# Attention softmax: normalising the probabilities before the transpose on two engines, with a row maximum taken in two parts

A Trainium2 kernel in raw Bass, reviewed for correctness before it was run.

## The reference

~~~python
import math
import jax
import jax.numpy as jnp
from jax import lax
import numpy as np
D_MODEL = 1024
BATCH = 1
SEQ = 512
DEPTH = 2
GRID_W = 64
CTX_LEN = 256
HEAD_DIM = 64
A_HEADS = 8
A_KV_HEADS = 2
B_HEADS = 8
WIN_R = 8
WIN_C = 16
C_HEADS = 4
C_DK = 128
C_DV = 128
CONV_K = 5
CHUNK = 64
Q_BLOCK = 128
D_FF = 4 * D_MODEL
N_BRANCH = 3
ROPE_BASE = 10000.0
EPS = 1e-6
A_Q = A_HEADS * HEAD_DIM
A_KV = A_KV_HEADS * HEAD_DIM
B_W = B_HEADS * HEAD_DIM
C_K = C_HEADS * C_DK
C_V = C_HEADS * C_DV
BRANCH_W = A_Q
IN_SPLITS = (A_Q, A_KV, A_KV, B_W, B_W, B_W, 2 * C_K + C_V, C_V, 2 * C_HEADS, 2 * C_HEADS, N_BRANCH * D_MODEL)
IN_OFFSETS = [int(o) for o in np.cumsum(IN_SPLITS)[:-1]]
N_IN = sum(IN_SPLITS)
F32 = jnp.float32
kernel_name = 'hybrid_dit_gqa_natten_gdelta'
def rms_norm(x, gain):
    xf = x.astype(F32)
    y = xf * lax.rsqrt(jnp.mean(xf * xf, axis=-1, keepdims=True) + EPS)
    return (y * gain.astype(F32)).astype(x.dtype)
def l2_norm(x):
    xf = x.astype(F32)
    return (xf * lax.rsqrt(jnp.sum(xf * xf, axis=-1, keepdims=True) + EPS)).astype(x.dtype)
def modulate(h, shift, scale):
    return h * (1 + scale) + shift
def heads(a, n):
    return a.reshape(*a.shape[:-1], n, a.shape[-1] // n)
def axial_rope(n_tok):
    t = jnp.arange(n_tok)
    row = (t // GRID_W).astype(F32)
    col = (t % GRID_W).astype(F32)
    axis_dim = HEAD_DIM // 2
    freqs = ROPE_BASE ** (-jnp.arange(0, axis_dim, 2, dtype=F32) / axis_dim)
    ang = jnp.concatenate([row[:, None] * freqs, col[:, None] * freqs], axis=-1)
    return jnp.cos(ang), jnp.sin(ang)
def apply_rope(x, cos, sin):
    xf = x.astype(F32).reshape(*x.shape[:-1], HEAD_DIM // 2, 2)
    x0, x1 = xf[..., 0], xf[..., 1]
    c, s = cos[:, None, :], sin[:, None, :]
    out = jnp.stack([x0 * c - x1 * s, x0 * s + x1 * c], axis=-1)
    return out.reshape(x.shape).astype(x.dtype)
def gqa_attend(q, k, v):
    s = jnp.einsum('bqhgd,bkhd->bhgqk', q, k).astype(F32) * (q.shape[-1] ** -0.5)
    p = jax.nn.softmax(s, axis=-1).astype(v.dtype)
    o = jnp.einsum('bhgqk,bkhd->bqhgd', p, v)
    return o.reshape(*o.shape[:2], -1)
def gqa_latent(q, k, v, kc, vc):
    B, S, H, dh = q.shape
    hkv = k.shape[2]
    k_all = jnp.concatenate([k, kc], axis=1)
    v_all = jnp.concatenate([v, vc], axis=1)
    qb = q.reshape(B, S // Q_BLOCK, Q_BLOCK, hkv, H // hkv, dh).swapaxes(0, 1)
    o = lax.map(lambda qi: gqa_attend(qi, k_all, v_all), qb)
    return o.swapaxes(0, 1).reshape(B, S, H * dh)
def neighbourhood_index(n_tok):
    rows = n_tok // GRID_W
    win_r = min(WIN_R, rows)
    t = jnp.arange(n_tok)
    r, col = t // GRID_W, t % GRID_W
    r0 = jnp.clip(r - win_r // 2, 0, rows - win_r)
    c0 = jnp.clip(col - WIN_C // 2, 0, GRID_W - WIN_C)
    kr = r0[:, None, None] + jnp.arange(win_r)[None, :, None]
    kcl = c0[:, None, None] + jnp.arange(WIN_C)[None, None, :]
    idx = (kr * GRID_W + kcl).reshape(n_tok, win_r * WIN_C)
    bidx = ((kr - r[:, None, None] + WIN_R - 1) * (2 * WIN_C - 1)
            + (kcl - col[:, None, None] + WIN_C - 1)).reshape(n_tok, win_r * WIN_C)
    return idx, bidx
def neighbourhood_latent(q, k, v, kc, vc, rpb):
    B, S, H, dh = q.shape
    idx, bidx = neighbourhood_index(S)
    nb = S // Q_BLOCK
    rpb_flat = rpb.reshape(H, -1)
    scale = dh ** -0.5
    def block(args):
        qi, ii, bi = args
        kg = jnp.take(k, ii, axis=1)
        vg = jnp.take(v, ii, axis=1)
        s_loc = jnp.einsum('bqhd,bqkhd->bhqk', qi, kg).astype(F32) * scale + rpb_flat[:, bi].astype(F32)[None]
        s_ctx = jnp.einsum('bqhd,bchd->bhqc', qi, kc).astype(F32) * scale
        p = jax.nn.softmax(jnp.concatenate([s_loc, s_ctx], axis=-1), axis=-1).astype(v.dtype)
        nk = ii.shape[-1]
        return (jnp.einsum('bhqk,bqkhd->bqhd', p[..., :nk], vg)
                + jnp.einsum('bhqc,bchd->bqhd', p[..., nk:], vc))
    qb = q.reshape(B, nb, Q_BLOCK, H, dh).swapaxes(0, 1)
    o = lax.map(block, (qb, idx.reshape(nb, Q_BLOCK, -1), bidx.reshape(nb, Q_BLOCK, -1)))
    return o.swapaxes(0, 1).reshape(B, S, H * dh)
def short_conv(x, w):
    y = lax.conv_general_dilated(x, w[:, None, :].astype(x.dtype), window_strides=(1,),
                                 padding=[(CONV_K // 2, CONV_K // 2)],
                                 dimension_numbers=('NWC', 'WIO', 'NWC'),
                                 feature_group_count=x.shape[-1])
    return jax.nn.silu(y)
def gdn_features(qkv, beta_raw, a_raw, conv_w, a_log, dt_bias):
    qkv = short_conv(qkv, conv_w)
    q, k, v = jnp.split(qkv, [C_K, 2 * C_K], axis=-1)
    q = l2_norm(heads(q, C_HEADS))
    k = l2_norm(heads(k, C_HEADS))
    v = heads(v, C_HEADS)
    beta = jax.nn.sigmoid(heads(beta_raw, 2).astype(F32))
    g = -jnp.exp(a_log.astype(F32)) * jax.nn.softplus(heads(a_raw, 2).astype(F32) + dt_bias.astype(F32))
    return q, k, v, beta, g
def gated_delta_chunked(q, k, v, beta, g, state0, with_output):
    B, T, H, dk = k.shape
    dv = v.shape[-1]
    n = T // CHUNK
    def chunks(a):
        a = a.astype(F32).reshape(B, n, CHUNK, H, *a.shape[3:])
        return jnp.moveaxis(a, 3, 2).swapaxes(0, 1)
    kc, vc, bc = chunks(k), chunks(v), chunks(beta)
    gc = jnp.cumsum(chunks(g), axis=-1)
    lower = jnp.tril(jnp.ones((CHUNK, CHUNK), dtype=bool))
    strict = jnp.tril(jnp.ones((CHUNK, CHUNK), dtype=bool), -1)
    decay = jnp.exp(jnp.where(lower, gc[..., :, None] - gc[..., None, :], -jnp.inf))
    kb = kc * bc[..., None]
    nil = jnp.where(strict, -jnp.einsum('nbhid,nbhjd->nbhij', kb, kc) * decay, 0.0)
    tinv = jnp.eye(CHUNK, dtype=F32) + nil
    power = nil
    for _ in range(int(math.log2(CHUNK)) - 1):
        power = power @ power
        tinv = tinv + tinv @ power
    w_v = tinv @ (vc * bc[..., None])
    k_cd = tinv @ (kb * jnp.exp(gc)[..., None])
    g_last = gc[..., -1]
    k_dec = kc * jnp.exp(g_last[..., None] - gc)[..., None]
    xs = (w_v, k_cd, k_dec, g_last)
    if with_output:
        qc = chunks(q) * (dk ** -0.5)
        xs = xs + (qc * jnp.exp(gc)[..., None], jnp.einsum('nbhid,nbhjd->nbhij', qc, kc) * decay)
    def step(state, inp):
        wv, kcd, kd, gl = inp[:4]
        v_new = wv - jnp.einsum('bhck,bhkv->bhcv', kcd, state)
        new_state = state * jnp.exp(gl)[..., None, None] + jnp.einsum('bhck,bhcv->bhkv', kd, v_new)
        if with_output:
            qd, aqk = inp[4:]
            o = jnp.einsum('bhck,bhkv->bhcv', qd, state) + jnp.einsum('bhij,bhjv->bhiv', aqk, v_new)
            return new_state, o
        return new_state, None
    state, outs = lax.scan(step, state0, xs)
    if not with_output:
        return None, state
    return outs.transpose(1, 0, 3, 2, 4).reshape(B, T, H, dv), state
def bidir_gated_delta(feat, cfeat, need_ctx):
    q, k, v, beta, g = feat
    cq, ck, cv, cbeta, cg = cfeat
    zero = jnp.zeros((k.shape[0], C_HEADS, C_DK, C_DV), F32)
    def flip(a):
        return jnp.flip(a, axis=1)
    oc_f, s_f = gated_delta_chunked(cq, ck, cv, cbeta[:, :, 0], cg[:, :, 0], zero, need_ctx)
    o_f, _ = gated_delta_chunked(q, k, v, beta[:, :, 0], g[:, :, 0], s_f, True)
    oc_r, s_r = gated_delta_chunked(flip(cq), flip(ck), flip(cv), flip(cbeta[:, :, 1]), flip(cg[:, :, 1]), zero, need_ctx)
    o_r, _ = gated_delta_chunked(flip(q), flip(k), flip(v), flip(beta[:, :, 1]), flip(g[:, :, 1]), s_r, True)
    o = o_f + flip(o_r)
    oc = oc_f + flip(oc_r) if need_ctx else None
    return o, oc
def gdn_output(o, z, o_norm):
    y = rms_norm(o, o_norm) * jax.nn.silu(heads(z, C_HEADS).astype(F32))
    return y.reshape(z.shape).astype(z.dtype)
def merge_branches(o_a, o_b, o_c, gate_raw, w_branch, w_out):
    br = jnp.einsum('btnc,ncd->btnd', jnp.stack([o_a, o_b, o_c], axis=-2), w_branch)
    gates = jax.nn.sigmoid(heads(gate_raw, N_BRANCH))
    return jnp.sum(gates * br, axis=-2) @ w_out
def sq_relu_mlp(h, w1, w2):
    return jnp.square(jax.nn.relu(h @ w1)) @ w2
def trunk_layer(x, xc, mod, mod_c, params, cos, sin, need_ctx):
    (norm_mix, w_in, q_norm_a, k_norm_a, rpb_b, conv_c, a_log_c, dt_bias_c, o_norm_c,
     w_branch, w_out, norm_ffn, w_ffn1, w_ffn2) = params
    sh_m, sc_m, gt_m, sh_f, sc_f, gt_f = jnp.split(mod, 6, axis=-1)
    csh_m, csc_m, cgt_m, csh_f, csc_f, cgt_f = jnp.split(mod_c, 6, axis=-1)
    h = modulate(rms_norm(x, norm_mix), sh_m, sc_m)
    hc = modulate(rms_norm(xc, norm_mix), csh_m, csc_m)
    (qa, ka, va, qb, kb, vb, qkv_c, z_c, beta_c, a_c, gate) = jnp.split(h @ w_in, IN_OFFSETS, axis=-1)
    (cqa, cka, cva, cqb, ckb, cvb, cqkv_c, cz_c, cbeta_c, ca_c, cgate) = jnp.split(hc @ w_in, IN_OFFSETS, axis=-1)
    qa = apply_rope(rms_norm(heads(qa, A_HEADS), q_norm_a), cos, sin)
    ka = apply_rope(rms_norm(heads(ka, A_KV_HEADS), k_norm_a), cos, sin)
    cka = rms_norm(heads(cka, A_KV_HEADS), k_norm_a)
    cva = heads(cva, A_KV_HEADS)
    o_a = gqa_latent(qa, ka, heads(va, A_KV_HEADS), cka, cva)
    ckb = heads(ckb, B_HEADS)
    cvb = heads(cvb, B_HEADS)
    o_b = neighbourhood_latent(heads(qb, B_HEADS), heads(kb, B_HEADS), heads(vb, B_HEADS), ckb, cvb, rpb_b)
    feat = gdn_features(qkv_c, beta_c, a_c, conv_c, a_log_c, dt_bias_c)
    cfeat = gdn_features(cqkv_c, cbeta_c, ca_c, conv_c, a_log_c, dt_bias_c)
    o_c, oc_c = bidir_gated_delta(feat, cfeat, need_ctx)
    o_c = gdn_output(o_c, z_c, o_norm_c)
    x = x + gt_m * merge_branches(o_a, o_b, o_c, gate, w_branch, w_out)
    x = x + gt_f * sq_relu_mlp(modulate(rms_norm(x, norm_ffn), sh_f, sc_f), w_ffn1, w_ffn2)
    if need_ctx:
        B, Lc = xc.shape[:2]
        cqa_h = rms_norm(heads(cqa, A_HEADS), q_norm_a).reshape(B, Lc, A_KV_HEADS, A_HEADS // A_KV_HEADS, HEAD_DIM)
        oc_a = gqa_attend(cqa_h, cka, cva)
        oc_b = gqa_attend(heads(cqb, B_HEADS)[:, :, :, None, :], ckb, cvb)
        oc_c = gdn_output(oc_c, cz_c, o_norm_c)
        xc = xc + cgt_m * merge_branches(oc_a, oc_b, oc_c, cgate, w_branch, w_out)
        xc = xc + cgt_f * sq_relu_mlp(modulate(rms_norm(xc, norm_ffn), csh_f, csc_f), w_ffn1, w_ffn2)
    return x, xc
def setup_inputs(seed: int = 0) -> dict:
    key = jax.random.key(seed)
    ks = jax.random.split(key, 24)
    def nrm(k, shape, scale):
        return scale * jax.random.normal(k, shape, F32)
    def gain(k, shape):
        return 1.0 + 0.02 * jax.random.normal(k, shape, F32)
    dt = jnp.exp(jax.random.uniform(ks[10], (DEPTH, 2, C_HEADS), F32, math.log(1e-3), math.log(1e-1)))
    return {
        'x': nrm(ks[0], (BATCH, SEQ, D_MODEL), 1.0),
        'c': nrm(ks[1], (BATCH, D_MODEL), 1.0),
        'ctx': nrm(ks[2], (BATCH, CTX_LEN, D_MODEL), 1.0),
        'c_ctx': nrm(ks[3], (D_MODEL,), 1.0),
        'w_mod': nrm(ks[4], (DEPTH, D_MODEL, 6 * D_MODEL), 0.5 * D_MODEL ** -0.5),
        'b_mod': nrm(ks[5], (DEPTH, 6 * D_MODEL), 0.01),
        'norm_mix': gain(ks[6], (DEPTH, D_MODEL)),
        'w_in': nrm(ks[7], (DEPTH, D_MODEL, N_IN), D_MODEL ** -0.5),
        'q_norm_a': gain(ks[8], (DEPTH, HEAD_DIM)),
        'k_norm_a': gain(ks[9], (DEPTH, HEAD_DIM)),
        'rpb_b': nrm(ks[11], (DEPTH, B_HEADS, 2 * WIN_R - 1, 2 * WIN_C - 1), 0.1),
        'conv_c': nrm(ks[12], (DEPTH, CONV_K, 2 * C_K + C_V), CONV_K ** -0.5),
        'a_log_c': jnp.log(jax.random.uniform(ks[13], (DEPTH, 2, C_HEADS), F32, 1.0, 16.0)),
        'dt_bias_c': dt + jnp.log(-jnp.expm1(-dt)),
        'o_norm_c': gain(ks[14], (DEPTH, C_DV)),
        'w_branch': nrm(ks[15], (DEPTH, N_BRANCH, BRANCH_W, D_MODEL), BRANCH_W ** -0.5),
        'w_out': nrm(ks[16], (DEPTH, D_MODEL, D_MODEL), D_MODEL ** -0.5),
        'norm_ffn': gain(ks[17], (DEPTH, D_MODEL)),
        'w_ffn1': nrm(ks[18], (DEPTH, D_MODEL, D_FF), D_MODEL ** -0.5),
        'w_ffn2': nrm(ks[19], (DEPTH, D_FF, D_MODEL), D_FF ** -0.5),
        'norm_final': gain(ks[20], (D_MODEL,)),
    }
def reference(x, c, ctx, c_ctx, w_mod, b_mod, norm_mix, w_in, q_norm_a, k_norm_a, rpb_b, conv_c,
              a_log_c, dt_bias_c, o_norm_c, w_branch, w_out, norm_ffn, w_ffn1, w_ffn2, norm_final):
    n_tok = x.shape[1]
    cos, sin = axial_rope(n_tok)
    xc = ctx
    for l in range(DEPTH):
        mod = (jax.nn.silu(c) @ w_mod[l] + b_mod[l])[:, None, :]
        mod_c = jax.nn.silu(c_ctx) @ w_mod[l] + b_mod[l]
        params = (norm_mix[l], w_in[l], q_norm_a[l], k_norm_a[l], rpb_b[l], conv_c[l], a_log_c[l],
                  dt_bias_c[l], o_norm_c[l], w_branch[l], w_out[l], norm_ffn[l], w_ffn1[l], w_ffn2[l])
        x, xc = trunk_layer(x, xc, mod, mod_c, params, cos, sin, l < DEPTH - 1)
    return rms_norm(x, norm_final)
_drawn_inputs = setup_inputs
def setup_inputs(seed=0):
    import zlib
    import numpy as np
    out = dict(_drawn_inputs(seed))
    spreads = {}
    factors = {'b_mod': 2.698,
     'norm_mix': 8.0,
     'q_norm_a': 8.0,
     'k_norm_a': 8.0,
     'rpb_b': 23.861,
     'o_norm_c': 8.0,
     'norm_ffn': 4.414,
     'norm_final': 8.768}
    for name, (base, spread) in spreads.items():
        noise = np.random.default_rng([zlib.crc32(name.encode()), seed]).standard_normal(out[name].shape)
        drawn = base * np.exp(spread * noise) if base else spread * noise
        out[name] = jnp.asarray(drawn.astype(out[name].dtype))
    for name, factor in factors.items():
        out[name] = (out[name] * factor).astype(out[name].dtype)
    return out
~~~

## The kernel before

This version passed the check below.

Parts that the change does not touch are left out, as marked.

~~~python
from contextlib import ExitStack
import numpy as np
import concourse.bass as bass
from concourse import mybir
F32 = mybir.dt.float32
F32R = mybir.dt.float32r
ALU = mybir.AluOpType
ACT = mybir.ActivationFunctionType
AX = mybir.AxisListType
P = 128
D = 1024
KC = D // P
LAT, CTX = 512, 256
TOK = LAT + CTX
TT, LT = TOK // P, LAT // P
DEPTH = 2
GRID_W, ROWS = 64, LAT // 64
HD = 64
A_H, A_KV, B_H, C_H = 8, 2, 8, 4
WIN_R, WIN_C = 8, 16
CONV = 5
FF = 4 * D
EPS = 1e-6
NEG = -1e30
SCALE = HD ** -0.5
O_QA, O_KA, O_VA, O_QB, O_KB, O_VB, O_QKV, O_Z, O_BETA, O_A, O_GATE = (
    int(v) for v in np.cumsum([0, 512, 128, 128, 512, 512, 512, 1536, 512, 8, 8]))
SLOT = KC * P
NRAW, NSPL = 3, 3
GF = 4
HALF = P // 2
ABREAST = 5
CUT = 496
LINE = 2048
C_ID, C_ONE, C_BLK, C_ROT, C_UI, C_LI, C_TRI, C_IDH, C_COS, C_SIN, C_MASK = (
    int(v) for v in np.cumsum([0, P, P, P, P, P, P, 4 * HALF, HALF, LAT, LAT]))
C_N = C_MASK + 3 * 32
R_BMOD, R_MIX, R_FFN, R_CONV, R_ONORM, R_QN, R_KN, R_FIN = 0, 48, 56, 64, 124, 125, 126, 127
def constants():
# ... lines 40 to 62 left out
    for pat, (q0, k0) in enumerate(((2, 1), (0, 0), (6, 4))):
        col = 8 * (q0 + half) + i % 8
        c0 = np.clip(col - WIN_C // 2, 0, GRID_W - WIN_C)
        kcol = np.repeat(8 * (k0 + np.arange(4)), 8) + np.tile(np.arange(8), 4)
# ... lines 67 to 69 left out
class Signal:
    def __init__(self, nc, ctx, name, book):
        self.sem = ctx.enter_context(nc.semaphore(name))
# ... lines 73 to 81 left out
def program(nc, a, out, x_store, skew, bias_rows, z_store, book):
    book["final"] = book.get("final", False)
    with ExitStack() as ctx:
        def sb(name, shape):
            return ctx.enter_context(nc.sbuf_tensor(name, shape, F32))
# ... lines 87 to 109 left out
        hh, hl = (ctx.enter_context(nc.sbuf_tensor(n, [P, KC, TOK], F32R)) for n in ("hh", "hl"))
# ... lines 111 to 121 left out
        R = sb("R", [P, RN])
# ... lines 123 to 129 left out
        PS = [ctx.enter_context(nc.psum_tensor(f"ps{i}", [P, 1024], F32)) for i in range(4)]
# ... lines 131 to 170 left out
        asq, arr = r(6144, TOK), r(6144 + TOK, TOK)
        rtmp = r(6144 + 2 * TOK, 2, LAT)
        qB, kB, vB = r(S0 + 5376, 4, TOK), r(S0 + 8448, 4, TOK), r(S0 + 11520, TT, 512)
        vS = r(S0 + 14592, 3, 512)
        vraw = r(S0 + 16128, 2, TOK)
        prob = {"A": [r(6144 + 2 * TOK * b, 2, TOK) for b in range(2)],
                "B": [r(S0 + at, 2, 512) for at in (3584, 17152)]}
        probT = {"A": r(S0 + 16128, 2, TT, P), "B": r(S0 + 16128, 2, 4, P)}
        ebias = r(S0, 4, 3, 256)
        eraw = r(S0 + 3072, 2, 8, 32)
        mT = r(S0, KC, TOK)
        mh, ml = (nc.alloc_sbuf_tensor_at(n, [P, KC, TOK], F32R, offset=r_at + 4 * o) for n, o in (("mh", 0), ("ml", S0)))
        gsig = r(S0 + 6144, 2, TOK)
        prow = sb("prow", [P, P])
        mrow = sb("mrow", [P, P])
        orec = mrow
        tiles = ([4, 5, 0, 1, 2, 3], [5, 4, 3, 2, 1, 0])
        masks = {k: cst[:, C_TRI + HALF * n:C_TRI + HALF * n + HALF] for n, k in enumerate(("UI", "LI", "US", "LS"))}
        ident_half = cst[:, C_IDH:C_IDH + HALF]
        NG = FF // P // GF
        b_steps = (((0,), (1, 2)), ((3,), (4,)), ((5,), (6, 7)), ((8,), (9,)), ((10,), (11,)))
        b_splits = ((2, 3, 4), (5, 6), (7, 8, 9), (10, 11), ())
        later_mods = ([(0, cb) for cb in range(4, 12)] + [(1, cb) for cb in range(4)], [(1, cb) for cb in range(4, 12)])
        mod_points = ([(-1, 2), (-1, 4)] + [(s, x) for s in range(TT - 1) for x in range(2)],
                      [(-1, 3)] + [(s, x) for s in range(TT - 1) for x in range(1 + s % 2)])
        mod_steps = [dict(zip(points, blocks)) for points, blocks in zip(mod_points, later_mods)]
        m_cum, m_strict, m_aq = ("UI", "LI"), ("LS", "US"), ("UI", "LI")
        def want_out(l, t):
            return l == 0 or t < LT
        def square_home(k):
            return sq_n[:, k // 6, :] if k in (0, 6) else ht[:, k % 3, :]
# ... lines 202 to 220 left out
        ps_full = [ctx.enter_context(nc.semaphore(f"ps_full{i}")) for i in range(4)]
        ps_free = [ctx.enter_context(nc.semaphore(f"ps_free{i}")) for i in range(4)]
        w_full = [ctx.enter_context(nc.semaphore(f"w_full{i}")) for i in range(NRAW)]
# ... lines 224 to 264 left out
        def att_pairs(l):
            return [(br, hp, t) for br in "AB" for hp in range(A_H // 2) for t in range(TT if l == 0 else LT)]
        def key_tiles(br, t):
            return 2 if t >= LT else (TT if br == "A" else 4)
        def score_ps(l, p):
# ... lines 270 to 274 left out
        w_in = a["w_in"]
        def cols(w, l, c0, n=P, r0=0, rn=KC):
            return w[l, r0 * P:(r0 + rn) * P, c0:c0 + n].rearrange("(k p) n -> p k n", p=P)
        c_order = [4, 5, 6, 7, 8, 9, 10, 11, 0, 1, 2, 3]
# ... lines 279 to 282 left out
        def plan():
            for l in range(DEPTH):
# ... lines 285 to 308 left out
                for g in range(FF // P // GF + 1):
# ... lines 310 to 312 left out
                    if g:
                        for i in range(4):
                            yield l, "ff2", 4 * (g - 1) + i, GF, \
                                [(0, 2 * P, cols(a["w_ffn2"], l, 2 * P * i, 2 * P, GF * (g - 1), GF))], True
        def parts(src):
            return src if isinstance(src, tuple) else (src,)
        slots = list(plan())
# ... lines 320 to 334 left out
        def late_home(n):
            return wboth[:, n % (2 * NSPL), :].rearrange("p (k n) -> p k n", k=2)
        def raw_weights(eng, l, name, i):
            if name == "mod" and (l, i) in late:
                n = late.index((l, i))
                eng.wait_ge(*late_in[n % (2 * NSPL)].at(n))
                return late_home(n)
            if l == 0 and name == "mod" and i < 16:
                eng.wait_ge(*mod_in[i].at())
                return mod_home(i)
            n, count, _ = where[l, name, i]
            eng.wait_ge(w_full[n % NRAW], count)
            return slot_view(wring, n % NRAW, l, name, i)
        def weights(pe, l, name, i=0):
# ... lines 349 to 354 left out
        def _(pe):
            turn["n"] = 0
            mm, tr = nc.tensor.matmul, nc.tensor.transpose
            def project(key, w, ntok, rhs=None, kn=KC, m0=0, ready=None, ps=None, done=True):
                (ah, al), (rh, rl) = w, rhs or (hh, hl)
                ps = take(pe, *key)[:, landing(ntok):landing(ntok) + ntok]
# ... lines 361 to 368 left out
                last.then_inc(*filled(*key))
            def project_abreast(jobs, ntok, ready, rhs=None):
                rh, rl = rhs or (hh, hl)
                homes = [take(pe, *key)[:, landing(ntok):landing(ntok) + ntok] for key, _ in jobs]
# ... lines 373 to 390 left out
            def modulation(l, cb):
                ps = take(pe, "mod", l, cb)
                for kk in range(4):
# ... lines 394 to 398 left out
                    if kk < 3:
                        last.then_inc(*pe_done.mark("mod", l, cb, kk))
                last.then_inc(*filled("mod", l, cb))
            def modulation_columns(l, cb):
                pe.wait_ge(*read("mod", l, cb))
                ps = take(pe, "modT", l, cb)
                tr(ps[:, 0:P], mrow[:, :], ident).then_inc(*filled("modT", l, cb))
            def b_project(l, x):
                name, m = ("qb", "kb", "vb")[x // 4], x % 4
# ... lines 408 to 427 left out
            def attention(l):
# ... lines 429 to 431 left out
                for p in range(len(work) + 2):
                    if p < len(work):
# ... lines 434 to 439 left out
                            pe.wait_ge(*read("vb", l, 3))
                            pe.wait_ge(*read("vbs", l, 3))
                        back = 1 if br == "A" or work[p - 1][0] == "A" else 2
                        if p:
                            pe.wait_ge(*act_done.at("exp", l, p - back, 1))
                        ps = score_ps(l, p)
                        ctx = (LAT, TOK)
                        if t >= LT:
                            runs = ((0, ctx),)
                        elif br == "A":
                            runs = ((0, (0, LAT)), (LAT, ctx))
                        else:
                            w0 = (0, 64, 192, 256)[t]
                            runs = ((0, (w0, w0 + 256)), (256, ctx))
                        for c0, (n0, n1) in runs:
                            for u in range(2):
                                lo = HD * u
                                q, k = (qk[:, hp, :], qk[:, 4, :]) if br == "A" else (qB[:, hp, :], kB[:, hp, :])
                                last = mm(ps[u][:, c0:c0 + n1 - n0], q[lo:lo + HD, t * P:t * P + P], k[lo:lo + HD, n0:n1],
                                          start=True, stop=True)
                        last.then_inc(*pe_done.mark("S", l, p))
                    if p >= 2:
                        br, hp, t = work[p - 2]
                        nk = key_tiles(br, t)
                        pe.wait_ge(*act_done.at("probT", l, p - 2))
                        pe.wait_ge(*dve_done.at("probT", l, p - 2))
                        if p >= 3:
                            pe.wait_ge(*dve_done.at("o", l, p - 3))
                        if br == "A":
                            vt = [va[:, b, :] for b in range(TT - nk, TT)]
                        else:
                            vt = [vB[:, 4, :], vB[:, 5, :]]
                            if t < LT:
                                vt = [(vB[:, 0, :], vB[:, 1, :]), (vS[:, 0, :], vS[:, 1, :]),
                                      (vS[:, 1, :], vS[:, 2, :]), (vB[:, 2, :], vB[:, 3, :])][t] + tuple(vt)
                        for b in range(nk):
                            for u in range(2):
                                c0 = HD * (u if br == "A" else 2 * hp + u)
                                mm(PS[3][HD * u:HD * u + HD, 512:512 + P], vt[b][:, c0:c0 + HD],
                                   probT[br][:, u, b, :], start=(b == 0), stop=(b == nk - 1))
                        pe.wait_ge(*dve_done.at("rsum", l, p - 2))
                        for u in range(2):
                            inv = stat[:, 2 * ((p - 2) % 4) + u, 1:2]
                            last = mm(PS[3][HD * u:HD * u + HD, 512 + P:512 + 2 * P], inv.to_broadcast([P, HD]), ident,
                                      start=True, stop=True)
                        last.then_inc(*pe_done.mark("O", l, p - 2))
                    if 1 <= p <= len(work):
                        br, hp, t = work[p - 1]
                        nk = key_tiles(br, t)
                        for u in range(2):
                            pe.wait_ge(*act_done.at("exp", l, p - 1, u))
                            for b in range(nk):
                                to = PS[2][:, 512 * u + P * b:512 * u + P * b + P] if b < 4 else \
                                    PS[3][:, 256 * u + P * (b - 4):256 * u + P * (b - 4) + P]
                                last = tr(to, prob[br][(p - 1) % 2][:, u, b * P:b * P + P], ident)
                            last.then_inc(*pe_done.mark("T", l, p - 1, u))
                pe.wait_ge(*dve_done.at("o", l, len(work) - 1))
            def halves(out, left, right):
                for h in range(C_H):
                    for lo in (0, HALF):
                        last = mm(out[lo:lo + HALF, h * HALF:h * HALF + HALF], left[lo:lo + HALF, h, :],
                                  right[lo:lo + HALF, h, :], start=True, stop=True)
                return last
            def head_spread(l, j):
                pe.wait_ge(*dve_done.at("crr", l, j))
                spread(take(pe, "csp", l, j), crr[:, j % 2, :], conv_cols(l, j)).then_inc(*filled("csp", l, j))
# ... lines 506 to 539 left out
            def inverse_products(l, s, i):
                ps = take(pe, "X", l, s, i)
                for d in range(2):
# ... lines 543 to 547 left out
                    last = halves(ps[:, 512 * d:512 * d + 256], power(d, i)[2], xbuf[s % 2][d])
                    last.then_inc(*(filled("X", l, s, i) if d else pe_done.mark("X", l, s, i)))
            turned = [None]
            def modulations(l, *point):
# ... lines 552 to 562 left out
            def part_sums(l, which, ps, q):
                t0, t1 = token_part(q)
                for k in (KC - 3, KC - 2, KC - 1):
                    pe.wait_ge(*(dve_done.at("sum", l, which, k, q) if k == KC - 3 else act_done.at("sq", l, which, k, q)))
                    last = quarter_sums(ps[:, t0:t1], (sq_n[:, 0, :] if k == KC - 3 else square_home(k))[:, t0:t1], t1 - t0,
                                        start=(k == KC - 3), stop=(k == KC - 1))
                last.then_inc(*pe_done.mark("ss", l, which, q))
            def part_spread(l, which, ps, q):
                t0, t1 = token_part(q)
                pe.wait_ge(*dve_done.at("rs", l, which, q))
                w = (t1 - t0) // 4
                for g in range(4):
                    last = mm(ps[:, t0 + g * w:t0 + g * w + w], ident[:, 32 * g:32 * g + 1].to_broadcast([P, P]),
                              quarter_home(q), start=True, stop=True)
                last.then_inc(*(filled("ss", l, which) if q else pe_done.mark("spread", l, which)))
            def tail_and_lead(tail, weights_of, rhs, l, which, lead, lead_weights, kn=KC, m0=lambda i: 0):
                (rh, rl), homes = rhs, [take(pe, *key) for key in tail]
                ps = take(pe, "ss", l, which)
                for q in range(2):
                    t0, t1 = token_part(q)
                    for i, key in enumerate(tail):
                        ah, al = (v[:, :, m0(i):m0(i) + P] for v in weights_of(i))
                        to = homes[i][:, t0:t1]
                        for k in range(kn):
                            mm(to, ah[:, k, :], rh[:, k, t0:t1], start=(k == 0), stop=False)
                            mm(to, ah[:, k, :], rl[:, k, t0:t1], start=False, stop=False)
                            last = mm(to, al[:, k, :], rh[:, k, t0:t1], start=False, stop=(k == kn - 1))
                        last.then_inc(*(filled(*key) if q else pe_done.mark("part", *key)))
                        if q and i < 2:
                            (part_sums, part_spread)[i](l, which, ps, 0)
# ... lines 593 to 629 left out
            def norm(l, which, ntok):
                ps = take(pe, "ss", l, which)
                for k in (KC - 3, KC - 2, KC - 1):
                    pe.wait_ge(*(dve_done.at("sum", l, which, k) if k == KC - 3 else act_done.at("sq", l, which, k)))
                    last = quarter_sums(ps, sq_n[:, 0, :] if k == KC - 3 else square_home(k), ntok,
                                        start=(k == KC - 3), stop=(k == KC - 1))
                last.then_inc(*pe_done.mark("ss", l, which))
                pe.wait_ge(*dve_done.at("rs", l, which))
                spread(ps, rs_n, ntok).then_inc(*filled("ss", l, which))
            pe.wait_ge(*consts_in.at())
            for l in range(DEPTH):
# ... lines 641 to 726 left out
                for s in range(TT):
# ... lines 728 to 743 left out
                    for c in range(2):
                        n = 2 * s + c
                        S = state[:, n % 2, :, :]
# ... lines 747 to 780 left out
                        for h in range(C_H):
                            for d in range(2):
                                ins = mm(so[d][:, h * P:h * P + P], kbuf[d][rows[d], h, :], vnbuf[d][rows[d], h, :],
                                         start=True, stop=True)
                                if h == C_H - 1:
                                    ins.then_inc(*(pe_done.mark("S", l, n, d, 0) if out_wanted else filled("so", l, n, d)))
                        if more:
                            inverse_products(l, s + 1, 2 * c)
# ... lines 789 to 816 left out
                for t in range(TT if l == 0 else LT):
# ... lines 818 to 821 left out
                    last.then_inc(*filled("oT", l, t))
                pe.wait_ge(*read("oT", l, (TT if l == 0 else LT) - 1))
                project(("qk", l, 4), weights(pe, l, "ka"), TOK)
                slot_read(l, "ka", 0, "qk", l, 4)
# ... lines 826 to 862 left out
                if l == DEPTH - 1:
                    pe.wait_ge(*params_in.at(DEPTH))
                    ps = take(pe, "params", DEPTH)
                    tr(ps[:, 0:KC], prow[0:KC, :], ident[0:KC, 0:KC]).then_inc(*filled("params", DEPTH))
                if l:
                    norm(l, "ffn", nt)
# ... lines 869 to 913 left out
            pe.wait_ge(*act_done.at("sq", DEPTH, "fin", KC - 1))
            token_sums(sums, square_home(KC - 1), False, True).then_inc(*filled("ssf"))
            turn_final(ps, 0, (KC - 1,)).then_inc(*filled("fin", 0))
            for t in range(1, LT):
# ... lines 918 to 921 left out
        def attention_scalar(eng, l):
            work = att_pairs(l)
            def exps(p, u):
                br, hp, t = work[p]
                n = key_tiles(br, t) * P
                eng.wait_ge(*dve_done.at("max", l, p, u))
                if p >= 2:
                    eng.wait_ge(*pe_done.at("T", l, p - 2, u))
                if p == len(work) // 2 + 1:
                    eng.wait_ge(*pe_done.at("O", l, p - 2))
                sl = 2 * (p % 4) + u
                nc.scalar.activation(prob[br][p % 2][:, u, 0:n], score_ps(l, p)[u][:, 0:n], ACT.Exp,
                                     bias=stat[:, sl, 0:1], accum_out=stat[:, sl, 1:2])\
                    .then_inc(*act_done.mark("exp", l, p, u))
            for p in range(len(work) + 2):
                late = p < len(work) and work[p][0] == "B"
                if p < len(work):
                    exps(p, 0)
                    if not late:
                        exps(p, 1)
                if p >= 2:
                    eng.wait_ge(*pe_done.at("O", l, p - 2))
                    nc.scalar.activation(orec[:, :], PS[3][:, 512 + P:512 + 2 * P], ACT.Copy)\
                        .then_inc(*act_done.mark("rsums", l, p - 2))
                if 1 <= p <= len(work):
                    br, hp, t = work[p - 1]
                    nk = key_tiles(br, t)
                    eng.wait_ge(*pe_done.at("T", l, p - 1, 0))
                    if p >= 2:
                        eng.wait_ge(*pe_done.at("O", l, p - 2))
                    nb = min(nk, 4)
                    ins = nc.scalar.activation(probT[br][:, 0, 0:nb, :],
                                               PS[2][:, 0:nb * P].rearrange("p (b n) -> p b n", b=nb), ACT.Copy)
                    if nk > 4:
                        eng.wait_ge(*pe_done.at("T", l, p - 1, 1))
                        ins = nc.scalar.activation(probT[br][:, :, 4:6, :],
                                                   PS[3][:, 0:512].rearrange("p (u b n) -> p u b n", u=2, b=2), ACT.Copy)
                    ins.then_inc(*act_done.mark("probT", l, p - 1))
                if late:
                    exps(p, 1)
        @block.sync
        def _(sp):
# ... lines 964 to 969 left out
            for n, (l, name, i, kn, pieces, _) in enumerate(slots):
                if (name, i) == ("qa", 0):
                    sp.wait_ge(*full("z", l, 3))
                    for m, (lm, im) in enumerate(late):
                        if (m >= 4 * len(later_mods[0])) != (l == 1):
                            continue
                        if m >= 2 * NSPL:
                            lb, ib = late[m - 2 * NSPL]
                            cb, kk = divmod(ib, 4)
                            sp.wait_ge(*(pe_done.at("mod", lb, cb, kk) if kk < 3 else full("mod", lb, cb)))
                        sp.dma_start(late_home(m), mod_slot(lm, im)[4][0][2])\
                            .then_inc(*late_in[m % (2 * NSPL)].mark(m, by=16))
# ... lines 982 to 997 left out
            for t in range(LT):
                sp.wait_ge(*read("fin", t))
                sp.dma_start(out[0, t * P:t * P + P, :], r(16384 + 1024 * t, 1024)).then_inc(*out_done.mark(t, by=16))
            sp.wait_ge(*out_done.at(LT - 1))
        @block.scalar
        def _(act):
            A = nc.scalar.activation
# ... lines 1005 to 1015 left out
            def root_part(l, which, q):
                act.wait_ge(*pe_done.at("ss", l, which, q))
                n = (LAT, CTX)[q]
                A(quarter_home(q), pair("ss", l, which)[:, token_part(q)[0]:token_part(q)[0] + n // 4], ACT.Sqrt,
                  scale=1.0 / D, bias=eps[:, 0:1]).then_inc(*act_done.mark("root", l, which, q))
            def affine_part(l, which, k, q):
# ... lines 1022 to 1029 left out
                else:
                    A(ht[:, k % 3, t0:t1], ht[:, k % 3, t0:t1], ACT.Identity, scale=gains[:, l, w, k, q:q + 1], bias=bias)\
                        .then_inc(*act_done.mark("aff", *key))
                    act.wait_ge(*act_done.at("aff", *key))
                    A(hh[:, k, t0:t1], ht[:, k % 3, t0:t1], ACT.Copy).then_inc(*act_done.mark("hhi", *key))
            def norm_tail(l, which, first, second, third):
                for k in range(KC - 3, KC):
# ... lines 1037 to 1055 left out
            def norm(l, which, ntok, first=0):
# ... lines 1057 to 1064 left out
                if l == 0 and which == "mix":
                    act.wait_ge(*full("ss", l, which))
                    A(rs_n[:, 0:ntok], pair("ss", l, which)[:, 0:ntok], ACT.Copy).then_inc(*free("ss", l, which))
                else:
                    act.wait_ge(*pe_done.at("ss", l, which))
                    A(rs_n[:, 0:ntok // 4], pair("ss", l, which)[:, 0:ntok // 4], ACT.Sqrt, scale=1.0 / D, bias=eps[:, 0:1])\
                        .then_inc(*act_done.mark("root", l, which))
# ... lines 1072 to 1076 left out
                for k in range(KC):
# ... lines 1078 to 1082 left out
                    else:
# ... lines 1084 to 1087 left out
                        act.wait_ge(*act_done.at("aff", l, which, k))
                        A(hh[:, k, 0:ntok], ht[:, k % 3, 0:ntok], ACT.Copy).then_inc(*act_done.mark("hhi", l, which, k))
            def final_gain(k):
                act.wait_ge(*read("params", DEPTH))
                act.wait_ge(*read("ff2", DEPTH - 1, NG - 1, k))
                A(fin_T[:, k, :], xT[:, k, 0:LAT], ACT.Copy, scale=pcols[:, 0, k:k + 1]).then_inc(*act_done.mark("fin", k))
            sent = [0]
            def high(l, name, i=0, ahead=2, cap=None):
                last = where[l, name, i][2] + ahead
                last = min(last, len(order) - 1 if cap is None else where[cap][2])
# ... lines 1098 to 1121 left out
            for l in range(DEPTH):
# ... lines 1123 to 1354 left out
                for j in range(FF // P):
# ... lines 1356 to 1363 left out
                    act.wait_ge(*dve_done.at("fsq", l, j))
                    A(fh[:, j // GF % 2, j % GF, 0:nt], f, ACT.Copy).then_inc(*act_done.mark("fhi", l, j))
                    if j % GF == GF - 1 and j >= GF:
                        for i in range(4):
# ... lines 1368 to 1394 left out
        def _(dve):
            V = nc.vector
# ... lines 1397 to 1401 left out
            def inverse_root(l, which, ntok):
                dve.wait_ge(*act_done.at("root", l, which))
                V.reciprocal(rs_n[:, 0:ntok // 4], rs_n[:, 0:ntok // 4]).then_inc(*dve_done.mark("rs", l, which))
            def norm(l, which, ntok):
                if (l, which) == (0, "mix"):
# ... lines 1407 to 1416 left out
                for k in range(KC + 1):
                    if k == KC and (l, which) != (0, "mix"):
                        dve.wait_ge(*dve_done.at("scaled", l, which, KC - 1))
                        V.memset(small[:, 61:62], 0.0).then_inc(*free("ss", l, which))
                    if k < KC and k >= 3:
                        dve.wait_ge(*dve_done.at("h", l, which, k - 3))
# ... lines 1423 to 1442 left out
            def residual_part(key, l, j, gate, q):
                t0, t1 = token_part(q)
                dve.wait_ge(*(full(*key) if q else pe_done.at("part", *key)))
                V.scalar_tensor_tensor(out=xT[:, j, t0:t1], in0=pair(*key)[:, t0:t1],
                                       scalar=modcs[:, l, gate + j, q:q + 1], in1=xT[:, j, t0:t1],
# ... lines 1448 to 1455 left out
            def root_inverse(l, which, q):
                dve.wait_ge(*act_done.at("root", l, which, q))
                V.reciprocal(quarter_home(q), quarter_home(q)).then_inc(*dve_done.mark("rs", l, which, q))
            def scaled_part(l, which, k, q):
                t0, t1 = token_part(q)
                w, key = int(which == "ffn"), (l, which, k) if q else (l, which, k, q)
                rs = pair("ss", l, which)[:, t0:t1]
                if k == 0:
                    dve.wait_ge(*(full("ss", l, which) if q else pe_done.at("spread", l, which)))
                if k >= 3:
                    dve.wait_ge(*dve_done.at("h", *((l, which, k - 3) if q else (l, which, k - 3, q))))
# ... lines 1467 to 1482 left out
            def norm_tail(l, which, keys, at, gate):
# ... lines 1484 to 1502 left out
                for q in range(2):
                    if q:
                        for k in range(KC + 1):
                            if k < KC:
                                scaled_part(l, which, k, 1)
                            if k:
                                low_part(l, which, k - 1, 1)
                    dve.wait_ge(*dve_done.at("scaled", *((l, which, KC - 1) if q else (l, which, KC - 1, q))))
                    V.memset(small[:, 61:62], 0.0).then_inc(*free("ss", l, which, by=1))
            def attention(l):
                work = att_pairs(l)
                for p in range(len(work) + 2):
                    if p < len(work):
                        br, hp, t = work[p]
                        n = key_tiles(br, t) * P
                        dve.wait_ge(*pe_done.at("S", l, p))
                        for u in range(2):
                            ps, sl = score_ps(l, p)[u], 2 * (p % 4) + u
                            if br == "B" and t < LT:
                                h = 2 * hp + u
                                dve.wait_ge(*pool_done.at("E", l, h))
                                V.tensor_tensor(ps[:, 0:256], ps[:, 0:256], ebias[:, h % 4, (1, 0, 0, 2)[t], :], ALU.add)\
                                    .then_inc(*dve_done.mark("bias", l, p, u))
                                dve.wait_ge(*dve_done.at("bias", l, p, u))
                            V.tensor_reduce(stat[:, sl, 0:1], ps[:, 0:n], AX.X, ALU.max, negate=True)\
                                .then_inc(*dve_done.mark("max", l, p, u))
                    if 1 <= p <= len(work):
                        sums = stat[:, 2 * ((p - 1) % 4):2 * ((p - 1) % 4) + 2, 1:2]
                        dve.wait_ge(*act_done.at("exp", l, p - 1, 1))
                        V.reciprocal(sums, sums).then_inc(*dve_done.mark("rsum", l, p - 1))
                    if p >= 2:
                        br, hp, t = work[p - 2]
                        dve.wait_ge(*act_done.at("rsums", l, p - 2))
                        ps, inv = PS[3][:, 512:512 + P], orec[:, :]
                        o = (oA if br == "A" else oB)[:, hp, t * P:t * P + P]
                        if br == "B" and t < LT:
                            o = by_window(oB[:, hp, 0:LAT])[:, 2 * t:2 * t + 2, :, :]
                            ps, inv = (v.rearrange("p (g r c) -> p g r c", g=2, r=8) for v in (ps, inv))
                        V.tensor_tensor(o, ps, inv, ALU.mult).then_inc(*dve_done.mark("o", l, p - 2))
                    if 1 <= p <= len(work):
                        br, hp, t = work[p - 1]
                        nb = min(key_tiles(br, t), 4)
                        dve.wait_ge(*pe_done.at("T", l, p - 1, 1))
                        if p >= 2:
                            dve.wait_ge(*pe_done.at("O", l, p - 2))
                        V.tensor_copy(probT[br][:, 1, 0:nb, :], PS[2][:, 512:512 + nb * P].rearrange("p (b n) -> p b n", b=nb))\
                            .then_inc(*dve_done.mark("probT", l, p - 1))
            def modulation(l, cb):
                dve.wait_ge(*full("mod", l, cb))
                if (l, cb) != (0, 0):
                    dve.wait_ge(*full("modT", *((l, cb - 1) if cb else (0, 11))))
                V.tensor_copy(mrow[:, :], pair("mod", l, cb)[:, 0:P]).then_inc(*free("mod", l, cb))
            def modulation_columns(l, cb):
                dve.wait_ge(*full("modT", l, cb))
# ... lines 1557 to 1571 left out
            V.memset(eps[:, 0:1], EPS)
            V.memset(eps[:, 1:2], HD * EPS).then_inc(*dve_done.mark("eps"))
            V.memset(ccol[:, :, :], 0.0).then_inc(*dve_done.mark("ccol0"))
            for l in range(DEPTH):
                nt = TOK if l == 0 else LAT
                pcol, modc = pcols[:, l, :], modcs[:, l, :, :]
                if l == 0:
# ... lines 1579 to 1586 left out
                    dve.wait_ge(*act_done.at("root0"))
                    V.reciprocal(small[:, 16:16 + TT], small[:, 8:8 + TT]).then_inc(*dve_done.mark("rs0"))
                    params(0)
                    for cb in range(4):
# ... lines 1591 to 1595 left out
                def decays(l):
# ... lines 1597 to 1602 left out
                    V.scalar_tensor_tensor(out=gtmp[:, :, :], in0=gt[:, :, :], scalar=-1.0, in1=gt[:, :, :],
                                           op0=ALU.mult, op1=ALU.max).then_inc(*dve_done.mark("absa", l))
                    dve.wait_ge(*act_done.at("expa", l))
                    V.tensor_scalar(gtmp[:, :, :], gtmp[:, :, :], 1.0, None, ALU.add).then_inc(*dve_done.mark("1+e", l))
                    dve.wait_ge(*act_done.at("lna", l))
                    V.scalar_tensor_tensor(out=gt[:, :, :], in0=gt[:, :, :], scalar=0.0, in1=gtmp[:, :, :],
                                           op0=ALU.max, op1=ALU.add).then_inc(*dve_done.mark("sp", l))
                    dve.wait_ge(*act_done.at("expA", l))
                    dve.wait_ge(*dve_done.at("sp", l))
# ... lines 1612 to 1625 left out
                for p in range(15):
# ... lines 1627 to 1632 left out
                    if p < 12:
# ... lines 1634 to 1637 left out
                        W = conv_cols(l, j) if conv_cols(l, j) == LAT else TOK + 4
# ... lines 1639 to 1651 left out
                    if p >= 3 and c_order[p - 3] < 8:
                        j = c_order[p - 3]
                        n = conv_cols(l, j) // 4
                        dve.wait_ge(*read("css", l, j))
                        V.reciprocal(crr[:, j % 2, 0:n], crr[:, j % 2, 0:n]).then_inc(*dve_done.mark("crr", l, j))
                    for name, dst, m in (("ktok", ktok, p - 5), ("vtok", vtok, p - 6)):
                        if 0 <= m < 4:
# ... lines 1659 to 1696 left out
                def inverse_sums(l, s, i):
                    for d in range(2):
                        dve.wait_ge(*(full("X", l, s, i) if d else pe_done.at("X", l, s, i)))
                        x = flat(xbuf[s % 2][d])
                        V.tensor_tensor(x, pair("X", l, s, i)[:, 512 * d:512 * d + 256], x, ALU.add)\
# ... lines 1702 to 1896 left out
        def _(pool):
            G = nc.gpsimd
# ... lines 1899 to 1931 left out
            for l in range(DEPTH):
# ... lines 1933 to 1995 left out
                def delta_keys(l, s, d):
# ... lines 1997 to 2006 left out
                    if s:
                        pool.wait_ge(*(pe_done.at("S", l, 2 * s - 1, d, 0) if want_out(l, tiles[0][s - 1])
                                       else full("so", l, 2 * s - 1, d)))
                    G.tensor_tensor(kbuf[d], ktok[:, t, :].rearrange("p (h n) -> p h n", h=C_H),
# ... lines 2011 to 2094 left out
                def bias(h):
                    pool.wait_ge(*e_in[h % 2].at(l, h))
                    if h >= 4:
                        pool.wait_ge(*dve_done.at("bias", l, na + per * (h // 2 - 2) + LT - 1, h % 2))
                    raw = eraw[:, h % 2, :, :].rearrange("p r (g c) -> p g r c", g=4)
                    for pat, (g0, r0, n) in enumerate(((0, 0, 4), (0, 1, 3), (1, 0, 3))):
# ... lines 2101 to 2106 left out
                for p in range(len(work)):
                    br, hp, t = work[p]
                    if p == na - 1:
                        pool.wait_ge(*pe_done.at("S", l, na - 1))
                        G.memset(ebias[:, :, 1, 192:256], NEG)
                        G.memset(ebias[:, :, 2, 0:64], NEG)
                        G.memset(eraw[:, :, :, :], 0.0).then_inc(*pool_done.mark("eraw0", l))
                        pool.wait_ge(*pool_done.at("eraw0", l))
                        for h in range(2):
                            bias_load(h)
                        for h in range(2):
                            bias(h)
                    if br == "B" and hp < 3 and t in (0, 1):
                        bias_load(2 * hp + 2 + t)
                    if br == "B" and hp < 3 and t in (2, 3):
                        bias(2 * hp + t)
                for i in range(1, 24):
                    split(l, "gate", i)
                    split(l, "br", i)
                    if i == 18:
                        pool.wait_ge(*full("br", l, 15))
                        pool.dma_start(R[:, XT0:RN], x_store).then_inc(*x_back.mark(l, by=16))
                for i in range(8):
                    split(l, "out", i)
                for i in range(2):
                    split(l, "ff1", i)
                for g in range(NG + 1):
                    if g < NG:
                        for i in range(max(GF * g, 2), GF * g + GF):
                            split(l, "ff1", i)
                    if g:
                        for i in range(4):
                            split(l, "ff2", 4 * (g - 1) + i)
_INS = ["x", "c", "ctx", "c_ctx", "w_mod", "b_mod", "norm_mix", "w_in", "q_norm_a", "k_norm_a", "rpb_b", "conv_c",
        "a_log_c", "dt_bias_c", "o_norm_c", "w_branch", "w_out", "norm_ffn", "w_ffn1", "w_ffn2", "norm_final"]
def build(nc, arrays, book):
    a = {k: nc.dram_tensor(f"in_{k}", v.shape, F32, kind="ExternalInput").ap() for k, v in arrays.items()}
    out = nc.dram_tensor("out_0", (1, LAT, D), F32, kind="ExternalOutput").ap()
    x_store = nc.dram_tensor("x_store", (P, KC * TOK), F32, kind="Internal").ap()
    skew = nc.dram_tensor("skew", (DEPTH, B_H, 8, 2 * WIN_R - 1, 24), F32, kind="Internal").ap()
    z_store = nc.dram_tensor("z_store", (P, 4, TOK), F32, kind="Internal").ap()
    bias_rows = nc.dram_tensor("bias_rows", (DEPTH, B_H, 64, 8, 24), F32, kind="Internal").ap()
# ... lines 2149 to 2162 left out
~~~

## The change

The attention loop no longer divides the product with the values by row sums that were broadcast through a matmul and copied out by the Scalar engine. Each exponentiated row is now multiplied by the reciprocal of its sum before it is transposed, the first head of a pair on GpSimd and the second on the Vector engine, so the output step becomes a plain copy from PSUM. For branch A latent queries, the Vector engine also starts the row maximum on the first 512 keys while the Tensor engine still computes the 256 context keys. This takes work off the Tensor and Scalar engines.

~~~diff
--- before.py
+++ after.py
@@ -182,9 +182,8 @@
         mh, ml = (nc.alloc_sbuf_tensor_at(n, [P, KC, TOK], F32R, offset=r_at + 4 * o) for n, o in (("mh", 0), ("ml", S0)))
         gsig = r(S0 + 6144, 2, TOK)
         prow = sb("prow", [P, P])
         mrow = sb("mrow", [P, P])
-        orec = mrow
         tiles = ([4, 5, 0, 1, 2, 3], [5, 4, 3, 2, 1, 0])
         masks = {k: cst[:, C_TRI + HALF * n:C_TRI + HALF * n + HALF] for n, k in enumerate(("UI", "LI", "US", "LS"))}
         ident_half = cst[:, C_IDH:C_IDH + HALF]
         NG = FF // P // GF
@@ -451,8 +450,10 @@
                         else:
                             w0 = (0, 64, 192, 256)[t]
                             runs = ((0, (w0, w0 + 256)), (256, ctx))
                         for c0, (n0, n1) in runs:
+                            if c0 and br == "A":
+                                last.then_inc(*pe_done.mark("S latents", l, p))
                             for u in range(2):
                                 lo = HD * u
                                 q, k = (qk[:, hp, :], qk[:, 4, :]) if br == "A" else (qB[:, hp, :], kB[:, hp, :])
                                 last = mm(ps[u][:, c0:c0 + n1 - n0], q[lo:lo + HD, t * P:t * P + P], k[lo:lo + HD, n0:n1],
@@ -474,21 +475,16 @@
                                       (vS[:, 1, :], vS[:, 2, :]), (vB[:, 2, :], vB[:, 3, :])][t] + tuple(vt)
                         for b in range(nk):
                             for u in range(2):
                                 c0 = HD * (u if br == "A" else 2 * hp + u)
-                                mm(PS[3][HD * u:HD * u + HD, 512:512 + P], vt[b][:, c0:c0 + HD],
-                                   probT[br][:, u, b, :], start=(b == 0), stop=(b == nk - 1))
-                        pe.wait_ge(*dve_done.at("rsum", l, p - 2))
-                        for u in range(2):
-                            inv = stat[:, 2 * ((p - 2) % 4) + u, 1:2]
-                            last = mm(PS[3][HD * u:HD * u + HD, 512 + P:512 + 2 * P], inv.to_broadcast([P, HD]), ident,
-                                      start=True, stop=True)
+                                last = mm(PS[3][HD * u:HD * u + HD, 512:512 + P], vt[b][:, c0:c0 + HD],
+                                          probT[br][:, u, b, :], start=(b == 0), stop=(b == nk - 1))
                         last.then_inc(*pe_done.mark("O", l, p - 2))
                     if 1 <= p <= len(work):
                         br, hp, t = work[p - 1]
                         nk = key_tiles(br, t)
                         for u in range(2):
-                            pe.wait_ge(*act_done.at("exp", l, p - 1, u))
+                            pe.wait_ge(*(dve_done if u else pool_done).at("prob", l, p - 1, u))
                             for b in range(nk):
                                 to = PS[2][:, 512 * u + P * b:512 * u + P * b + P] if b < 4 else \
                                     PS[3][:, 256 * u + P * (b - 4):256 * u + P * (b - 4) + P]
                                 last = tr(to, prob[br][(p - 1) % 2][:, u, b * P:b * P + P], ident)
@@ -938,12 +934,8 @@
                 if p < len(work):
                     exps(p, 0)
                     if not late:
                         exps(p, 1)
-                if p >= 2:
-                    eng.wait_ge(*pe_done.at("O", l, p - 2))
-                    nc.scalar.activation(orec[:, :], PS[3][:, 512 + P:512 + 2 * P], ACT.Copy)\
-                        .then_inc(*act_done.mark("rsums", l, p - 2))
                 if 1 <= p <= len(work):
                     br, hp, t = work[p - 1]
                     nk = key_tiles(br, t)
                     eng.wait_ge(*pe_done.at("T", l, p - 1, 0))
@@ -1514,32 +1506,47 @@
                 for p in range(len(work) + 2):
                     if p < len(work):
                         br, hp, t = work[p]
                         n = key_tiles(br, t) * P
-                        dve.wait_ge(*pe_done.at("S", l, p))
+                        split = br == "A" and t < LT
+                        dve.wait_ge(*pe_done.at("S latents" if split else "S", l, p))
                         for u in range(2):
                             ps, sl = score_ps(l, p)[u], 2 * (p % 4) + u
                             if br == "B" and t < LT:
                                 h = 2 * hp + u
                                 dve.wait_ge(*pool_done.at("E", l, h))
                                 V.tensor_tensor(ps[:, 0:256], ps[:, 0:256], ebias[:, h % 4, (1, 0, 0, 2)[t], :], ALU.add)\
                                     .then_inc(*dve_done.mark("bias", l, p, u))
                                 dve.wait_ge(*dve_done.at("bias", l, p, u))
+                            if split:
+                                if u:
+                                    dve.wait_ge(*dve_done.at("max", l, p, 0))
+                                V.tensor_reduce(stat[:, sl, 0:1], ps[:, 0:LAT], AX.X, ALU.max, negate=True)
+                                dve.wait_ge(*pe_done.at("S", l, p))
+                                V.tensor_reduce(small[:, 57:58], ps[:, LAT:TOK], AX.X, ALU.max, negate=True)\
+                                    .then_inc(*dve_done.mark("max parts", l, p, u))
+                                dve.wait_ge(*dve_done.at("max parts", l, p, u))
+                                V.tensor_tensor(stat[:, sl, 0:1], stat[:, sl, 0:1], small[:, 57:58], ALU.min)\
+                                    .then_inc(*dve_done.mark("max", l, p, u))
+                                continue
                             V.tensor_reduce(stat[:, sl, 0:1], ps[:, 0:n], AX.X, ALU.max, negate=True)\
                                 .then_inc(*dve_done.mark("max", l, p, u))
-                    if 1 <= p <= len(work):
-                        sums = stat[:, 2 * ((p - 1) % 4):2 * ((p - 1) % 4) + 2, 1:2]
-                        dve.wait_ge(*act_done.at("exp", l, p - 1, 1))
-                        V.reciprocal(sums, sums).then_inc(*dve_done.mark("rsum", l, p - 1))
+                        for u in range(2):
+                            total = stat[:, 2 * (p % 4) + u, 1:2]
+                            dve.wait_ge(*act_done.at("exp", l, p, u))
+                            V.reciprocal(total, total).then_inc(*dve_done.mark("inverse", l, p, u))
+                        dve.wait_ge(*dve_done.at("inverse", l, p, 1))
+                        pr = prob[br][p % 2][:, 1, 0:n]
+                        V.tensor_scalar(pr, pr, total, None, ALU.mult).then_inc(*dve_done.mark("prob", l, p, 1))
                     if p >= 2:
                         br, hp, t = work[p - 2]
-                        dve.wait_ge(*act_done.at("rsums", l, p - 2))
-                        ps, inv = PS[3][:, 512:512 + P], orec[:, :]
+                        dve.wait_ge(*pe_done.at("O", l, p - 2))
+                        ps = PS[3][:, 512:512 + P]
                         o = (oA if br == "A" else oB)[:, hp, t * P:t * P + P]
                         if br == "B" and t < LT:
                             o = by_window(oB[:, hp, 0:LAT])[:, 2 * t:2 * t + 2, :, :]
-                            ps, inv = (v.rearrange("p (g r c) -> p g r c", g=2, r=8) for v in (ps, inv))
-                        V.tensor_tensor(o, ps, inv, ALU.mult).then_inc(*dve_done.mark("o", l, p - 2))
+                            ps = ps.rearrange("p (g r c) -> p g r c", g=2, r=8)
+                        V.tensor_copy(o, ps).then_inc(*dve_done.mark("o", l, p - 2))
                     if 1 <= p <= len(work):
                         br, hp, t = work[p - 1]
                         nb = min(key_tiles(br, t), 4)
                         dve.wait_ge(*pe_done.at("T", l, p - 1, 1))
@@ -2119,8 +2126,13 @@
                     if br == "B" and hp < 3 and t in (0, 1):
                         bias_load(2 * hp + 2 + t)
                     if br == "B" and hp < 3 and t in (2, 3):
                         bias(2 * hp + t)
+                    n = key_tiles(br, t) * P
+                    pool.wait_ge(*dve_done.at("inverse", l, p, 0))
+                    pr = prob[br][p % 2][:, 0, 0:n]
+                    G.tensor_tensor(pr, pr, stat[:, 2 * (p % 4), 1:2].to_broadcast([P, n]), ALU.mult)\
+                        .then_inc(*pool_done.mark("prob", l, p, 0))
                 for i in range(1, 24):
                     split(l, "gate", i)
                     split(l, "br", i)
                     if i == 18:
~~~

## The check

The check is the build for the chip, then a run in the instruction-level simulator with its race detector on. The run must end, and the outputs must be finite and agree with the reference within bounds. The ways it can end:

A. it passes
B. a data race: two accesses to the same memory (SBUF, PSUM or DRAM) that nothing orders, a PSUM bank conflict among them
C. a semaphore race: a wait that different increments can meet, or an increment or clear that is not ordered with a wait and can change what the wait sees
D. deadlock or hang: instructions wait on each other for ever, whether the build finds the cycle, the simulator stops, or the run times out
E. NaN or inf turns up in an output or on the way
F. wrong values: finite, but they differ from the reference by more than the check allows
G. a read of memory that was never written or still holds another tile's data, or an access out of bounds
H. the build refuses the kernel: no space, an operand or instruction that the hardware rules do not allow, or a check of the builder such as low-precision accumulation
I. the chip stops the program with an error

## The review, before the run

**Circular waits (highest risk).** The Vector engine now blocks in trip p on `act_done.at("exp", l, p, u)`. Before, it waited on trip p-1.
- In branch B, `exps(p, 1)` comes after the Scalar engine's probT(p-1), which needs T(p-1, 0) and O(p-2).
- T(p-1, 0) needs GpSimd `prob` (p-1, 0), which needs `inverse` (p-1, 0) from Vector trip p-1.
- O(p-2) needs Vector probT(p-2) and o(p-3), both issued in Vector trip p-1.
- S(p) needs exp of p-1 or p-2. Nothing leads back into Vector trip p after its maxima.
- At p = len/2+1 the extra wait on O(p-2) also rests only on trip p-1.
- The tail holds: trips len and len+1 only drain T, probT, O and o.

**GpSimd inside the chain.** Trip na-1 waits for S(na-1) and builds bias 0 and 1 before its `prob`. S(na-1)'s own wait is only on exp(na-2, 1). `bias(4)` runs in trip na+per+2 and waits for Vector `bias` at na+3, which is earlier; `bias(6)` waits for na+per+3, also earlier. The old kernel already needed GpSimd to reach trip na-1 before branch B, so the work ahead of the loop should not depend on branch B. The `gate` and `br` splits after the loop merely start later.

**PSUM banks.** Branch A scores take 768 columns per head, and the runs start at 0 and 512. After `S latents` the Vector engine reads columns 0:512, one full 2 KiB bank, while matmuls write 512:768 in the next bank. It waits for `S` before reading `ps[:, LAT:TOK]`. The next S(p+1) waits for exp(p, 1), which follows both maxima. The output bank `PS[3][:, 512:512 + P]` has one reader, which waits on O(p-2); the next O waits on o.

**Probability buffers.** The order is exp, `inverse`, in-place multiply, T, and then exp(p+2, u), which waits on T(p, u). T waits on `(dve_done if u else pool_done).at("prob", l, p - 1, u)`, so both in-place writers are ordered before the transpose and before the overwrite. After the loop, `total` and `pr` both mean head 1; GpSimd uses index 0 and `2 * (p % 4)`. These match.

**`stat` and `small`.** `stat` rotates over four trips. exp(p+4, 0) waits on T(p+2, 0), which is after GpSimd's read in trip p. `small[:, 57:58]` is rewritten for u=1 only after `max` (p, 0); the next trip follows exp(p, 1). The first partial reduce has no increment, but it precedes the one marked `max parts` on the same in-order queue. The `eps` memsets already rely on that pattern.

**Semaphore counts.** `S latents` is marked once per branch A trip with t < LT, on the last matmul of run 0. The Vector engine waits on it under the same condition (`split`). Context queries have one run with c0 = 0 and use `S`. Two `inverse` marks per trip serve waits for u=0 and u=1. One `prob` mark per engine per trip serves one T wait. Each semaphore is raised by its own engine in order.

**Removed waits.** The Scalar engine loses its `rsums` wait, but probT(p-1) still waits on O(p-2). After attention it waits for the Vector engine's last `o`, so ordering at the end remains.

**Numerics and shapes.** Both parts are negated maxima, so `ALU.min` gives the negated overall maximum. Each sum is at least about 1, so the reciprocal is safe. The copy of `[P, 2, 8, 8]` keeps the shape that the old multiply used. Branch B uses n = 512 for latent tiles and 256 for context tiles, inside its buffers. GpSimd touches SBUF only, and its broadcast is a step-0 read.

**Least trusted place:** `small[:, 57:58]`. Other columns of `small` serve norms and dummy writes, some in code not shown; a second user of column 57 would give wrong values or a race. A hidden use of the key `inverse` or of `orec` is a smaller doubt.

Chances: A 86%, B 4%, C 1%, D 4%, E 0.5%, F 2%, G 0.5%, H 1.5%, I 0.5%.

Forecast: A.

## The result

The version passed the check. It also gave the right result on a Trainium2 chip.

## Why

The run shows that the version holds. The reasons below come from reading the code. No variant with a wait removed was run, so every "slip" below is not run.

**The new Vector wait on the same trip.** In Vector trip p, `dve.wait_ge(*act_done.at("exp", l, p, u))` now stands before the `o` copy for p-2 and the probT copy for p-1.
- For a branch B trip, the Scalar engine issues exp(p, 1) only after its own probT(p-1). That needs T(p-1, 0) and O(p-2). In the first branch B trip of layer 1 it also needs T(p-1, 1), which waits for the Vector multiply of trip p-1.
- On the Tensor engine, O(p-2) waits for both probT(p-2) and for `o` of p-3. Vector trip p-1 issues its shares of these.
- T(p-1, 0) waits for GpSimd's `prob`, which needs `inverse` from Vector trip p-1.

Nothing leads back to the work that Vector trip p still has ahead of it. A shift of one trip would have closed the loop. If exp(p, 1) had needed O(p-1), Vector would wait for it before issuing probT(p-1), the copy that O(p-1) needs.

**GpSimd in the chain.** In its trip, GpSimd runs `bias_load` or `bias` before its wait on `inverse`. bias(4) runs at trip na+per+2 and waits for the Vector mark `bias` of trip na+3, with per at least 4. That mark is always from an earlier trip.

**In-place multiplies.** Exp writes `prob`, `inverse` follows, and then each engine multiplies its own head in place. T waits by `pe.wait_ge(*(dve_done if u else pool_done).at("prob", l, p - 1, u))`. Exp(p+2, u) waits for T(p, u). Keeping the old wait on `exp` would have let the transpose read rows while they were being scaled.

**The branch change.** `prob["B"][1]` spans S0+17152 to S0+18176, and `probT["A"]` spans S0+16128 to S0+17664, so they overlap. The Scalar wait at `p == len(work) // 2 + 1` holds exp(na+1) until O(na-1), the last read of `probT["A"]`. The new multiplies on that buffer come after that exp.

**The split maximum.** The first run covers columns 0:512, which is one whole 2 KiB bank, and the context run starts at 512. The Vector engine reads the first bank after `S latents` and the second only after `S`. A split inside a bank would have put a Vector read and a matmul write in the same bank. The mark needs `c0` nonzero and branch A, which picks the same trips as `split`, so no wait lacks its mark.

**Scratch and row statistics.** The second head writes `small[:, 57:58]` only after `dve.wait_ge(*dve_done.at("max", l, p, 0))`. The next trip's write follows exp(p, 1), which itself waited for `max` (p, 1). The first partial reduce has no mark, but it precedes the marked one in the same queue. `stat` rotates over four trips. Exp(p+2, 0) waits for T(p, 0), which waits for GpSimd's multiply in trip p, and exp(p+4, 0) comes later on the in-order Scalar queue.

**Numbers.** Both parts are negated maxima, so `ALU.min` gives the negated larger one. With `ALU.max` the shift would be the smaller maximum, and exponents could become positive and overflow. As before the change, each row contains exp(0), so the reciprocal is of a sum of about 1 or more. Scaling before the product with the values, not after it, changes only rounding, and the bounds were met.

**Not settled.** Other uses of column 57 of `small` may stand in lines left out; the pass shows only that none did harm. Whether the change is faster is not shown.

## On a chip

A simulator pass leaves open whether the chip orders the unmarked partial reduce before the `ALU.min` that reads its result; the Trainium skill's page "VectorE: DVE Perf Modes" says that back-to-back Vector instructions can read stale data without a semaphore, and that one intervening Vector instruction removed this in the cases it measured. Here the second reduce and a wait on its completion stand between the two, and the chip run gave the right result. The run says nothing about margins or speed.

## The review in hindsight

The forecast of A was right. The deciding step was tracing the new same-trip wait back through each engine: "O(p-2) needs Vector probT(p-2) and o(p-3), both issued in Vector trip p-1", followed by "Nothing leads back into Vector trip p after its maxima". That closed the hang by counting trips. The bank argument for `S latents` and the chain from exp to multiply to T to the next exp closed the race in the same way.

One step was thinner than the rest. At p = len/2+1 the review checked the extra Scalar wait only as a possible link in a cycle. It did not say what that wait protects: the overlap of `prob["B"][1]` with `probT["A"]`, which the printed offsets show and into which the new multiplies now write. The conclusion does not change, because those multiplies follow the guarded exp. The doubt about `small[:, 57:58]` was fair on the printed lines, and the pass found no harm there.

## What to carry to other kernels

When a wait moves from the previous trip to the current one in a software-pipelined loop, list what the engine still has to issue after that wait, and check that the awaited instruction depends on none of it, engine by engine. When a new in-place step enters a chain, every reader that needs the new values must be ordered after its completion, not just after the old producer, and that step must also come before the next overwrite. When a read is started early on part of a PSUM result, split at a bank boundary and still wait for the matmul that finishes that part: the PSUM page says that two engines in the same bank and quadrant at the same time collide even at different addresses.
